# A change to a kernel

A Trainium2 kernel in raw Bass. Each change is traced through the code before it is run; then its result is given, and at the end why.

## The inputs

From the reference program:

~~~python
D_MODEL = 2048
BATCH = 1
SEQ = 1024
DEPTH = 1
D_MIX = D_MODEL
D_CONV = D_MIX // 2
CONV_GROUPS = 8
CONV_WIDTH = 31
D_SSD = D_MIX - D_CONV
SSD_HEAD_DIM = 64
SSD_HEADS = D_SSD // SSD_HEAD_DIM
SSD_GROUPS = 2
SSD_STATE = 128
SSD_CONV_WIDTH = 4
SSD_CHUNK = 128
SSD_XBC = D_SSD + 2 * SSD_GROUPS * SSD_STATE
D_IN_TOTAL = 2 * D_CONV + D_SSD + SSD_XBC + SSD_HEADS
N_EXPERTS = 32
N_EXPERT_GROUPS = 8
EXPERTS_PER_GROUP = N_EXPERTS // N_EXPERT_GROUPS
TOP_K = 2
D_EXPERT = 512
MOE_BLOCK = 128
EPS = 1e-6
kernel_name = "hymba_conformer_ssd_grouped_moe_adaln"
_drawn_inputs = setup_inputs
def setup_inputs(seed: int = 0) -> dict:
    key = jax.random.key(seed)
    ks = jax.random.split(key, 26)
    f32 = jnp.float32
    n = lambda k, s, sc: jax.random.normal(k, s, f32) * sc
    gn = SSD_GROUPS * SSD_STATE
    dt0 = jnp.exp(jax.random.uniform(ks[13], (DEPTH, SSD_HEADS), f32)
                  * (np.log(0.1) - np.log(1e-3)) + np.log(1e-3))
    return {
        "x": n(ks[0], (BATCH, SEQ, D_MODEL), 1.0),
        "c": n(ks[1], (BATCH, D_MODEL), 1.0),
        "w_mod": n(ks[2], (DEPTH, D_MODEL, 6 * D_MODEL), 0.5 * D_MODEL ** -0.5),
        "b_mod": n(ks[3], (DEPTH, 6 * D_MODEL), 0.02),
        "norm1_w": 1.0 + n(ks[4], (DEPTH, D_MODEL), 0.02),
        "w_in": n(ks[5], (DEPTH, D_MODEL, D_IN_TOTAL), D_MODEL ** -0.5),
        "conv_dw_w": n(ks[6], (DEPTH, CONV_WIDTH, D_CONV), CONV_WIDTH ** -0.5),
        "conv_dw_b": n(ks[7], (DEPTH, D_CONV), 0.02),
        "conv_ln_w": 1.0 + n(ks[8], (DEPTH, D_CONV), 0.02),
        "conv_ln_b": n(ks[9], (DEPTH, D_CONV), 0.02),
        "ssd_conv_w": n(ks[10], (DEPTH, SSD_CONV_WIDTH, SSD_XBC), SSD_CONV_WIDTH ** -0.5),
        "ssd_conv_b": n(ks[11], (DEPTH, SSD_XBC), 0.02),
        "a_log": jnp.log(jax.random.uniform(ks[12], (DEPTH, SSD_HEADS), f32, 1.0, 16.0)),
        "dt_bias": dt0 + jnp.log(-jnp.expm1(-dt0)),
        "d_skip": 1.0 + n(ks[14], (DEPTH, SSD_HEADS), 0.02),
        "ssd_norm_w": 1.0 + n(ks[15], (DEPTH, D_SSD), 0.02),
        "w_out": n(ks[16], (DEPTH, D_MIX, D_MODEL), D_MIX ** -0.5),
        "norm2_w": 1.0 + n(ks[17], (DEPTH, D_MODEL), 0.02),
        "w_router": n(ks[18], (D_MODEL, N_EXPERTS), D_MODEL ** -0.5),
        "router_bias": n(ks[19], (N_EXPERTS,), 0.01),
        "w_gate": n(ks[20], (DEPTH, N_EXPERTS, D_MODEL, D_EXPERT), D_MODEL ** -0.5),
        "w_up": n(ks[21], (DEPTH, N_EXPERTS, D_MODEL, D_EXPERT), D_MODEL ** -0.5),
        "w_down": n(ks[22], (DEPTH, N_EXPERTS, D_EXPERT, D_MODEL), D_EXPERT ** -0.5),
        "final_norm_w": 1.0 + n(ks[23], (D_MODEL,), 0.02),
    }
def setup_inputs(seed=0):
    import zlib
    import numpy as np
    out = dict(_drawn_inputs(seed))
    spreads = {}
    factors = {'norm1_w': 3.723,
     'conv_dw_b': 13.842,
     'conv_ln_w': 21.635,
     'conv_ln_b': 23.286,
     'ssd_conv_b': 10.229,
     'd_skip': 51.264,
     'ssd_norm_w': 18.681,
     'final_norm_w': 8.13,
     'norm2_w': 4.422}
    for name, (base, spread) in spreads.items():
        noise = np.random.default_rng([zlib.crc32(name.encode()), seed]).standard_normal(out[name].shape)
        drawn = base * np.exp(spread * noise) if base else spread * noise
        out[name] = __import__('jax').numpy.asarray(drawn.astype(out[name].dtype))
    for name, factor in factors.items():
        out[name] = (out[name] * factor).astype(out[name].dtype)
    return out
~~~

## The kernel

This version passes the check below. Parts that the changes do not touch are left out, as marked.

~~~python
from contextlib import ExitStack
import numpy as np
import concourse.bass as bass
from concourse import mybir
F32 = mybir.dt.float32
U32 = mybir.dt.uint32
I32 = mybir.dt.int32
F32R = mybir.dt.float32r
ALU = mybir.AluOpType
ACT = mybir.ActivationFunctionType
X = mybir.AxisListType.X
ds = bass.ds
P = 128
D = 2048
KT = D // P
SEQ = 1024
TT = SEQ // P
DC = 1024
DS = 1024
# ... lines 20 to 22 left out
XBC = DS + 4 * P
XT = XBC // P
H = 16
HD = 64
COL_G, COL_Z, COL_XBC, COL_DT = DC, 2 * DC, 2 * DC + DS, 2 * DC + DS + XBC
# ... lines 28 to 39 left out
V_TAP, V_CB, V_LNW, V_LNB, V_STAP, V_SB, V_SNW, V_D, NV = 0, 31, 32, 33, 34, 38, 39, 40, 41
class Order:
    def __init__(self, eng, sem, base=0):
        self.eng, self.sem, self.base, self.n = eng, sem, base, 0
    def __call__(self, ins):
        self.n += 1
        ins.then_inc(self.sem, 1)
        self.eng.wait_ge(self.sem, self.base + self.n)
def hybrid_layer(nc, x, c, w_mod, b_mod, norm1_w, w_in, conv_dw_w, conv_dw_b, conv_ln_w, conv_ln_b,
# ... lines 49 to 57 left out
    xbc_d = scratch("xbc_d", (XT, P, SEQ))
# ... lines 59 to 67 left out
    def sem(name):
        assert name not in sems
        sems[name] = nc.alloc_semaphore(name=name)
        return sems[name]
# ... lines 72 to 79 left out
    def bcast(v, n):
        return row_of(v).broadcast_to((P, n))
    with top:
        ps = top.enter_context(nc.psum_tensor("ps", [P, 8 * 512], F32))
# ... lines 84 to 92 left out
        vecs = sb(top, "vecs", [P, XT, NV])
# ... lines 94 to 104 left out
        NA, NB = CT, XT // 3
        EARLY, LATE, CHUNKS = 5, 6, 7
        MOD_COLS = (2 * D, 4 * D, 3 * D, 5 * D)
        with ExitStack() as st:
# ... lines 109 to 170 left out
            dx = [dd[:, TT * H * n:TT * H * (n + 1)].rearrange("p (j h) -> p j h", h=H) for n in range(8)]
            s_da, s_cs0, s_csr, s_cse, s_cst, s_dcs = (sem("da_ready"), sem("cs_summed"), sem("cs_copied"), sem("cs_exp_ready"),
# ... lines 173 to 185 left out
            s_y, s_zs, s_ys, s_ms = sem("conv_out"), sem("z_stored"), sem("y_stored"), sem("modp_stored")
            s_pad, s_dtc, s_dtt = sem("xbc_padded"), sem("dt_copied"), sem("dt_transposed")
            s_cb, s_xo, s_xs = sem("xbc_conv_done"), sem("xbc_silu"), sem("xbc_stored")
# ... lines 189 to 200 left out
            def late_rows(n):
                a = EARLY * NA + LATE * n + max(0, min(n, 9) - 3)
                return range(a, a + LATE + (3 <= n < 9) if n < XT - 1 else a)
# ... lines 204 to 228 left out
            def evacuate_x(eng, copy, j, done):
                for q in range(4):
                    eng.wait_ge(s_xtr, 4 * j + q + 1)
                    at = xt_bank(4 * j + q)
                    copy(hT[:, 4 * q:4 * q + 4, j * P:(j + 1) * P],
                         ps[:, at:at + 512].rearrange("p (a b) -> p a b", b=P)).then_inc(done, 1)
            ys_at = [h_at + 1152]
            def over(name, shape, dt=F32, size=4):
                t = nc.alloc_sbuf_tensor_at(name, shape, dt, offset=ys_at[0])
                ys_at[0] += (int(np.prod(shape[1:])) * size + 31) // 32 * 32
                return t
# ... lines 240 to 244 left out
            ys = over("ys", [P, 2, 2, TT // 2, CT, P], F32R)
            xc = over("xc", [P, 3, XT, P])
            zc = over("zc", [P, 2, CT, P])
            csb = over("csb", [P, 3, H, P])
            ee = over("ee", [P, 3, H, P])
            cbm = over("cbm", [P, 2, P])
            xd = over("xd", [P, H, HD])
            xdd = over("xdd", [P, H, HD])
            btok = over("btok", [P, 2, 2, P])
            hst = over("hst", [P, H, HD])
            snrow = over("snrow", [P, DS])
            diagd = over("diagd", [P, CT, P])
            ysj = over("ysj", [P, 512], mybir.dt.bfloat16, 2)
# ... lines 258 to 268 stand in the diff
            s_csb = [sem(f"cs_rows_loaded{b}") for b in range(3)]
            s_x5, s_x6 = sem("first_x_tiles_loaded"), sem("last_x_tile_written")
# ... lines 271 to 278 stand in the diff
            def heads(a):
                return a.rearrange("p (h d) -> p h d", d=HD)
            def per_head(a, j):
                return a[:, j, :, None].broadcast_to((P, H, HD))
# ... lines 283 to 285 left out
                return a.rearrange("p (q l) -> p q l", l=P)
            def xbc_tile(n):
                return (n + XT // 2) % XT
            def ssd_sync(sp):
# ... lines 290 to 301 stand in the diff
                        sp.wait_ge(s_zt, j - 1)
                    sp.dma_start(zc[:, j % 2, :, :], zs_d[:, :, cols].rearrange("a p n -> p a n")).then_inc(s_zl[j % 2], 16)
                sp.wait_ge(s_wu[2], 2 * (NA + NB))
                sp.wait_ge(s_xs, 16 * (XT - 1))
                LAST = xbc_tile(XT - 1)
                sp.dma_start(xc[:, 0, LAST + 1:, :], xbc_d[LAST + 1:, :, 0:P].rearrange("a p n -> p a n")).then_inc(s_ch[0], 16)
                sp.wait_ge(s_zs, 16 * NA)
                sp.wait_ge(s_cst, 16)
                load(0)
                sp.dma_start(xc[:, 0, 0:LAST, :], xbc_d[0:LAST, :, 0:P].rearrange("a p n -> p a n")).then_inc(s_x5, 16)
                sp.wait_ge(s_xs, 16 * XT)
                load(1)
                sp.wait_ge(s_ms, 16 * CHUNKS)
                sp.dma_start(snrow[:], bcast(ssd_norm_w, DS)).then_inc(s_sn, 16)
                for j in range(2, TT):
                    load(j)
                sp.wait_ge(s_cb, XT)
                for q in range(3):
                    sp.dma_start(wraw_o[:, q, :], wo_v[:, CT + q, 0:512]).then_inc(s_wo[q], 16)
            def pe_cb(pe, j):
                pe.wait_ge(s_ch[j % 3], 16 * (j // 3) + 16)
                pe.wait_ge(s_cbm, j)
                for g in range(2):
                    pe.matmul(ps[:, BANK_C + g * P:BANK_C + (g + 1) * P], xc[:, j % 3, 8 + g, :], xc[:, j % 3, 10 + g, :],
                              start=True, stop=True)
                for g in range(2):
# ... lines 328 to 344 stand in the diff
                last.then_inc(s_zt, 1)
            def pe_diag(pe, j):
                if j == 0:
                    pe.wait_ge(s_dg, CT)
                pe.wait_ge(s_xd, j + 1)
                pe.wait_ge(s_ysm, j)
                for g in range(2):
                    pe.wait_ge(s_m, 2 * j + g + 1)
                    for q in range(4 * g, 4 * g + 4):
# ... lines 354 to 361 stand in the diff
                for g in range(2):
                    last = pe.matmul(ps[:, BANK_O + 512 * g:BANK_O + 512 * g + 512], xc[:, j % 3, 10 + g, :],
                                     hst[:, 8 * g:8 * g + 8, :].rearrange("p h d -> p (h d)"), start=True, stop=True)
                last.then_inc(s_yo, 1)
# ... lines 366 to 374 stand in the diff
                m = 2 * j + g
                pe.wait_ge(s_yn, m + 1)
                pe.wait_ge(s_lo, m)
                for a in range(4):
                    last = pe.transpose(ps[:, BANK_T + a * P:BANK_T + (a + 1) * P],
                                        yn[:, j % 2, 512 * g + a * P:512 * g + (a + 1) * P], ident[:])
# ... lines 381 to 415 stand in the diff
                        act.wait_ge(s_st, j - 1)
                    act.activation(btok[:, j % 2, :, :].rearrange("p g n -> p (g n)"),
                                   ps[:, BANK_C + 2 * P:BANK_C + 4 * P], ACT.Copy).then_inc(s_bt, 1)
                def decay(j, g):
# ... lines 420 to 433 stand in the diff
                        act.wait_ge(s_ysq, 2 * j + g)
                        act.activation(ysj[:], yt[:, j % 2, 512 * g:512 * g + 512], ACT.Square,
                                       accum_out=yssq[:, j, g:g + 1]).then_inc(s_ysq, 1)
                    act.wait_ge(s_ysq, 2 * j + 2)
                    act.activation(ystd[:, j, :], yssq[:, j, :], ACT.Sqrt, bias=epsc[:], scale=1.0 / (4 * P)).then_inc(s_sd2, 1)
                def round_y(j, g):
                    act.wait_ge(s_ytr, 2 * j + g + 1)
                    act.activation(toks(0, g, j), tiles(ps[:, BANK_T:BANK_T + 512]), ACT.Copy).then_inc(s_hi, 1)
                act.wait_ge(s_wu[2], 2 * (NA + NB))
# ... lines 443 to 468 stand in the diff
                def mask(j):
                    dve.wait_ge(s_cbp, j + 1)
                    dve.wait_ge(s_bt, j + 1)
                    dve.wait_ge(s_m, 2 * j)
                    dve.tensor_tensor(cbm[:], ps[:, BANK_C:BANK_C + 2 * P].rearrange("p (g l) -> p g l", g=2),
                                      tri[:, None, :].broadcast_to((P, 2, P)), ALU.mult).then_inc(s_cbm, 1)
                    dve.wait_ge(s_cbm, j + 1)
# ... lines 476 to 485 stand in the diff
                    dve.tensor_tensor(toks(1, g, j), tiles(ps[:, BANK_T:BANK_T + 512]), toks(0, g, j).bitcast(F32),
                                      ALU.subtract).then_inc(s_lo, 1)
                dve.wait_ge(s_wu[2], 2 * (NA + NB))
# ... lines 489 to 532 stand in the diff
                @block.sync
                def _(sp):
                    for j in range(TT):
                        sp.dma_start(xin[:, j, :], x[j * P:(j + 1) * P, :]).then_inc(s_x[j], 16)
# ... lines 537 to 570 left out
                    for n in range(XT):
# ... lines 572 to 575 left out
                def _(pool):
# ... lines 577 to 593 left out
                    def store_mod(c):
                        m, turn = mod_slot((c + 1) * KT - 1)
                        pool.wait_ge(s_wm2u[m], turn + 1)
                        pool.dma_start(modp_d[c, :, :], macc2[:]).then_inc(s_ms, 16)
                    for r in range(CHUNKS * KT):
# ... lines 599 to 601 left out
                        if r == EARLY * NA + 2:
                            pool.wait_ge(s_conv, NA)
                        if turn > 0:
                            pool.wait_ge(s_wm2u[m], turn)
# ... lines 606 to 616 stand in the diff
                        return
                    k = 2 * r + 1
                    eng.wait_ge(s_wu[k % 3], 2 * it + k // 3 + 1)
                def round_w(act, k, it):
# ... lines 621 to 623 left out
                    act.activation(wih[:, s, :, :], wraw_i[:, s, :, :], ACT.Copy).then_inc(s_wr, 1)
# ... lines 625 to 679 left out
                def _(pe):
# ... lines 681 to 695 left out
                    def mod_columns(part):
                        pe.wait_ge(s_mrow, part + 1)
                        for a in range(PT):
                            at = sum_bank(part) + 2 * a
                            last = pe.matmul(ps[:, at:at + 2], mrows[:, a * P:(a + 1) * P], pick[:], start=True, stop=True)
                        last.then_inc(s_mcol, 1)
                    for j in range(TT):
                        pe.wait_ge(s_xn, j + 1)
                        for q in range(4):
                            wait_xt_bank_free(pe, 4 * j + q - 6)
                            for a in range(4):
                                t = 4 * q + a
                                at = xt_bank(4 * j + q) + a * P
                                last = pe.transpose(ps[:, at:at + P], xin[:, j, t * P:(t + 1) * P], ident[:])
# ... lines 710 to 716 left out
                        if j == TT - 2:
                            pe.wait_ge(s_vrow, 8 * 16)
                            for ct in range(XT):
# ... lines 720 to 774 left out
                    for n in range(3, XT):
# ... lines 776 to 784 left out
                def act_square(act, n, split=True):
                    act.wait_ge(s_d, n)
                    act.wait_ge(s_ys, 16 * (n - 1))
                    act.activation(sq[:], dd[:], ACT.Square).then_inc(s_sq, 1)
                    if split:
                        act.wait_ge(s_sq, n)
                        act.activation(stat_hi[:], sq[:], ACT.Copy).then_inc(s_shi, 1)
                def act_round_conv(act, n):
                    act.wait_ge(s_conv, n)
                    act.wait_ge(s_var, n - 1)
                    act.activation(stat_hi[:], acc[:], ACT.Copy).then_inc(s_ahi, 1)
                def act_sd(act, n):
                    act.wait_ge(s_var, n)
                    act.activation(sq[:], ps[:, 3072:4096], ACT.Sqrt, bias=epsc[:]).then_inc(s_sd, 1)
                def act_finish(act, n, tile):
                    act.wait_ge(s_nrm, n)
                    act.activation(sq[:], dd[:], ACT.Silu, scale=vecs[:, tile, V_LNW:V_LNW + 1].rearrange("p a b -> p (a b)"),
                                   bias=vecs[:, tile, V_LNB:V_LNB + 1].rearrange("p a b -> p (a b)")).then_inc(s_y, 1)
                    act.wait_ge(s_y, n)
                    act.dma_start(ycv_d[tile, :, :].rearrange("a p n -> (a p) n"), sq[:]).then_inc(s_ys, 16)
                def act_gates(act, it):
                    tile_done(act, 0, it)
                    act.wait_ge(s_zs, 16 * it)
                    act.activation(sg[:], ps[:, 0:1024], ACT.Sigmoid).then_inc(s_sig, 1)
                def act_z(act, it):
# ... lines 810 to 813 left out
                    act.dma_start(zs_d[ds(it, 1), :, :].rearrange("a p n -> (a p) n"), sg[:]).then_inc(s_zs, 16)
                def act_pad(act, r, it):
                    tile_done(act, r, it + NA)
                    act.wait_ge(s_cb, 3 * it + r)
                    act.activation(xpad[:, STAPS - 1:], ps[:, 1024 * r:1024 * r + 1024], ACT.Copy).then_inc(s_pad, 1)
                def act_xbc(act, r, it):
                    n = 3 * it + r
                    act.wait_ge(s_cb, n + 1)
                    act.wait_ge(s_xs, 16 * n)
                    act.activation(sg[:], acc[:], ACT.Silu).then_inc(s_xo, 1)
                    act.wait_ge(s_xo, n + 1)
                    act.dma_start(xbc_d[xbc_tile(n), :, :], sg[:]).then_inc(s_xs, 16)
                @block.scalar
                def _(act):
# ... lines 828 to 831 left out
                    rows = [(V_TAP, TAPS, DC, conv_dw_w[0]), (V_CB, 1, DC, conv_dw_b), (V_LNW, 1, DC, conv_ln_w),
                            (V_LNB, 1, DC, conv_ln_b), (V_STAP, STAPS, XBC, ssd_conv_w[0]), (V_SB, 1, XBC, ssd_conv_b),
                            (V_SNW, 1, DS, ssd_norm_w)]
# ... lines 835 to 840 left out
                    for g in range(2):
# ... lines 842 to 847 left out
                        act.activation(std[:, 4 * g:4 * g + 4], ssq[:, 4 * g:4 * g + 4], ACT.Sqrt, bias=epsc[:],
                                       scale=1.0 / D).then_inc(s_std, 1)
                    for j in range(TT):
                        if j not in EVAC_BY_VECTOR:
                            evacuate_x(act, lambda dst, src: act.activation(dst, src, ACT.Copy), j, s_xea)
                    for k in range(3):
                        round_w(act, k, 0)
                    def round_h(t):
                        act.wait_ge(s_mt, t + 1)
                        act.activation(hh[:, t, :], htmp[t % 3][:], ACT.Copy).then_inc(s_mh, 1)
# ... lines 858 to 886 left out
                    act.activation(meanr[:], ones[:], ACT.Copy, scale=1.0 / P).then_inc(s_mr, 1)
# ... lines 888 to 892 left out
                    act.wait_ge(s_zs, 16 * NA)
# ... lines 894 to 902 left out
                    act.wait_ge(s_ys, 16 * NA)
                    act.wait_ge(s_dtl, 48)
                    act.activation(wdh, wdt, ACT.Copy).then_inc(s_wdr, 1)
                    act.activation(acol[:], acol[:], ACT.Exp).then_inc(s_de, 1)
# ... lines 907 to 910 left out
                    for i in range(1, NB):
# ... lines 912 to 915 left out
                        if i == 2:
                            act.wait_ge(s_dtp, 1)
                            act.activation(sq[0:2 * H, :], ps[0:2 * H, 3072:4096], ACT.Copy).then_inc(s_dtc, 1)
# ... lines 919 to 924 left out
                        if i == 2:
                            act.wait_ge(s_dx, 1)
                            act.activation(dx[1], dx[1], ACT.Exp).then_inc(s_de, 1)
                        act_xbc(act, 1, i)
# ... lines 929 to 935 stand in the diff
                            act.activation(dx[1], dx[1], ACT.Exp).then_inc(s_cse, 1)
                            act.activation(dx[0], dx[0], ACT.Exp).then_inc(s_cse, 1)
                        act_pad(act, 2, i)
                        if i == 2:
                            act.wait_ge(s_dx, 2)
                            act.activation(dx[3], dx[2], ACT.Ln).then_inc(s_de, 1)
                        if more:
                            round_w(act, 2, NA + i + 1)
                        else:
                            act.wait_ge(s_cb, XT)
                            act.activation(xc[:, 0, xbc_tile(XT - 1), :], acc[:, 0:P], ACT.Silu).then_inc(s_x6, 1)
# ... lines 947 to 965 left out
                def dve_taps(dve, order, it, k0, k1):
                    for k in range(k0, k1):
# ... lines 968 to 972 left out
                        ins = dve.scalar_tensor_tensor(out=acc[:], in0=u[:, k:k + SEQ], scalar=vcur[:, V_TAP + k:V_TAP + k + 1],
                                                       in1=acc[:], op0=ALU.mult, op1=ALU.add)
                        if k < TAPS - 1:
                            order(ins)
                        else:
                            ins.then_inc(s_conv, 1)
                            dve.wait_ge(s_conv, it + 1)
                def dve_mod(dve, r):
                    t, (m, turn) = r % KT, mod_slot(r)
                    if t == 0 and r > 0:
                        dve.wait_ge(s_ms, 16 * (r // KT))
                    dve.wait_ge(s_wm2[m], 16 * turn + 16)
                    if t == 0:
                        ins = dve.tensor_scalar(macc2[:], mslot[m], cact[:, t:t + 1], None, ALU.mult)
                    else:
                        ins = dve.scalar_tensor_tensor(out=macc2[:], in0=mslot[m], scalar=cact[:, t:t + 1],
                                                       in1=macc2[:], op0=ALU.mult, op1=ALU.add)
                    ins.then_inc(s_wm2u[m], 1)
# ... lines 991 to 1021 left out
                def dve_xbc(dve, order, r, it):
# ... lines 1023 to 1026 left out
                    if n == XT - 1:
# ... lines 1028 to 1034 left out
                    for k in range(1, STAPS):
                        for row in rows[k - 1:k]:
                            dve_mod(dve, row)
                        ins = dve.scalar_tensor_tensor(out=acc[:], in0=xpad[:, k:k + SEQ],
                                                       scalar=vcur3[:, r, V_STAP + k:V_STAP + k + 1],
                                                       in1=acc[:], op0=ALU.mult, op1=ALU.add)
                        if k < STAPS - 1:
                            order(ins)
                    ins.then_inc(s_cb, 1)
# ... lines 1044 to 1047 left out
                def _(dve):
# ... lines 1049 to 1090 left out
                    dve.tensor_copy(vecs[:, :, 0:V_D], ps[:, 3584:3584 + XT * V_D].rearrange("p (a b) -> p a b", b=V_D)).then_inc(s_colv, 1)
                    for r in range(2):
                        dve.tensor_copy(vecs[HD * r:HD * r + HD, 0:CT, V_D],
                                        dsk[HD * r:HD * r + HD, :].rearrange("p (q r) -> p r q", r=2)[:, r, :])
# ... lines 1095 to 1135 left out
                    def dt_input():
                        dve.wait_ge(s_dtt, 1)
                        orderc(dve.tensor_tensor(v, ps[:, 3584:3584 + TT * H].rearrange("p (j h) -> p j h", h=H),
                                                 dtb[:, None, :].broadcast_to((P, TT, H)), ALU.add))
# ... lines 1140 to 1145 left out
                    def dt_finish():
# ... lines 1147 to 1154 left out
                        dve.scalar_tensor_tensor(out=da[:], in0=dtt[:], scalar=-1.0,
                                                 in1=acol[:, None, :].broadcast_to((P, TT, H)),
                                                 op0=ALU.mult, op1=ALU.mult).then_inc(s_da, 1)
                    def cs_copies():
                        dve.wait_ge(s_cs0, 1)
                        flat = lambda a: a.rearrange("p j h -> p (j h)")
# ... lines 1161 to 1167 stand in the diff
                    dve_xbc(dve, orderb, 0, 0)
                    split_w(dve, 2, NA + 1)
                    for row in late_rows(0)[3:]:
                        dve_mod(dve, row)
# ... lines 1172 to 1199 left out
                    dve.wait_ge(s_cse, 2)
# ... lines 1201 to 1208 left out
        with ExitStack() as st:
# ... lines 1210 to 1242 left out
            flat = lambda a: a.rearrange("p a b -> p (a b)")
            small = flat(da[:])
            ssq2, std2, rst2 = small[:, 0:TT], small[:, TT:2 * TT], small[:, 2 * TT:3 * TT]
            scol, bcol, crow = small[:, 32:32 + KT], small[:, 48:48 + KT], small[:, 64:64 + E]
            mcol = flat(dtt[:])
# ... lines 1248 to 1328 left out
            def place(name, shape, dt=F32, at=None):
                if at is None:
                    at = place_at[0]
                    place_at[0] += (int(np.prod(shape[1:])) * 4 + 31) // 32 * 32
                return nc.alloc_sbuf_tensor_at(name, shape, dt, offset=ys_off + at)
# ... lines 1334 to 1411 left out
            BANK_GU, BANK_D, BANK_X, BANK_H, BANK_G2 = 0, 512, 1536, 2560, 1536
# ... lines 1413 to 1420 left out
            with nc.Block() as block:
# ... lines 1422 to 1430 left out
                def logits(pe, j, ts=range(KT), part=0):
                    pe.wait_ge(s_xe, group(j, ts[-1] // 4) + 1)
                    at = lcols(j, part)
                    for t in ts:
                        last = pe.matmul(ps[:, at:at + E], x1T_tile(j)[:, t * P:(t + 1) * P], wrs[:, t, :],
# ... lines 1436 to 1495 left out
                def transpose_rows(pe, ts):
                    v = xrow[:].rearrange("p (c t) -> p t c", t=KT // 2)
                    for t in ts:
                        last = pe.transpose(ps[:, BANK_X + t * P:BANK_X + (t + 1) * P], v[:, t, :], ident[:])
# ... lines 1500 to 1667 left out
                def _(pe):
                    for g in range(PIECES):
# ... lines 1670 to 1685 left out
                        if g in SUMS:
# ... lines 1687 to 1692 left out
                            for q in range(2):
                                at = 2048 + 1024 * (c % 2) + 512 * q
# ... lines 1695 to 1700 left out
                        if g == HALF + 7:
                            pe.wait_ge(s_wrs, 2)
                            pe.matmul(ps[:, 3584:4096], ones[:], flat(wrb[:]), start=True, stop=True).then_inc(s_cm, 1)
# ... lines 1704 to 1762 left out
                def _(act):
                    for t in range(2):
                        act.dma_start(landing(t), ycv_d[t, :, :]).then_inc(s_yl[t], 16)
                    def round_y(t):
                        act.wait_ge(s_yl[t], 16)
                        for h in range(2):
                            ins = act.activation(yc[:, h, 0, :, t, :],
                                                 landing(t)[:, 512 * h:512 * h + 512].rearrange("p (j m) -> p j m", m=P), ACT.Copy)
                        ins.then_inc(s_yhi, 1)
                    def squares(b, js=range(HT)):
                        for j in js:
                            jj = HT * (b // 4) + j
                            act.wait_ge(s_res, HT * b + j + 1)
                            if b + j > 0:
                                act.wait_ge(s_sqp, HT * b + j)
                            act.activation(sqj[:], x1_tile(jj)[:, 512 * (b % 4):512 * (b % 4) + 512], ACT.Square,
                                           accum_out=ssqp[:, jj, b % 4:b % 4 + 1]).then_inc(s_sqp, 1)
                    def std(half):
                        act.wait_ge(s_sq2, half + 1)
                        act.activation(std2[:, HT * half:HT * half + HT], ssq2[:, HT * half:HT * half + HT], ACT.Sqrt,
                                       bias=epsc[:], scale=1.0 / D).then_inc(s_std2, 1)
                    def evacuate(j, q):
# ... lines 1785 to 1793 left out
                        act.activation(x1T_tile(j)[:, 512 * q:512 * q + 512], ps[:, tbank(g):tbank(g) + 512],
                                       ACT.Copy).then_inc(s_xe, 1)
                    def norm_tile(j):
# ... lines 1797 to 1801 left out
                        act.activation(h2_tile(j), x1_tile(j), ACT.Identity, scale=rst2[:, j:j + 1]).then_inc(s_h2, 1)
                    def exp_logits(half):
                        act.wait_ge(s_ls, half + 1)
                        act.activation(rex[:, HT * half:HT * half + HT, :], lsum, ACT.Exp, scale=-1.0).then_inc(s_rex, 1)
                    for g in range(PIECES):
# ... lines 1807 to 1809 left out
                        act.activation(woh[:, g % 3, :], wraw_o[:, g % 3, :], ACT.Copy).then_inc(s_wor, 1)
                        if g + 2 < CT:
                            act.dma_start(landing(g + 2), ycv_d[g + 2, :, :]).then_inc(s_yl[g + 2], 16)
                        if g == CT:
                            act.dma_start(biasr[:], row_of(router_bias).broadcast_to((P, E))).then_inc(s_bi, 16)
                        if 1 <= g <= CT:
                            round_y(g - 1)
                        for c in range(6):
# ... lines 1818 to 1823 left out
                            if c >= 2 and g == SUMS[c] + 4:
                                act.wait_ge(s_row, c + 1)
                                at = 2048 + 1024 * (c % 2)
                                act.activation(mslot[0:1, :], ps[0:1, at:at + 1024], ACT.Copy).then_inc(s_rc, 1)
# ... lines 1828 to 1846 left out
                        for j in range(HT):
                            if g == xt_piece(j) + 7:
# ... lines 1849 to 1851 left out
                                act.activation(lgt[:], ps[:, BANK_L:BANK_L + P], ACT.Copy).then_inc(s_lc, 1)
                        if g == HALF + 63:
                            act.wait_ge(s_ll, HT + 1)
                            act.activation(lgl[:].rearrange("p j m -> p (j m)"), ps[:, BANK_L:BANK_L + HT * P], ACT.Copy).then_inc(s_lc, 1)
# ... lines 1856 to 1872 left out
                    act.activation(g2row[:], ps[:, BANK_G2:BANK_G2 + HALF_ROW], ACT.Copy).then_inc(s_g2, 1)
# ... lines 1874 to 1885 left out
                    def std_last(j0, j1):
                        act.wait_ge(s_sq3, j1)
                        act.activation(rst3[:, j0:j1], ssq3[:, j0:j1], ACT.Sqrt, bias=epsc[:], scale=1.0 / D).then_inc(s_std3, 1)
# ... lines 1889 to 1903 left out
                    act.activation(prst[:], pssq[:], ACT.Sqrt, bias=epsc[:], scale=1.0 / D).then_inc(s_std3, 1)
                @block.vector
                def _(dve):
# ... lines 1907 to 1931 left out
                    def g2_row(r):
# ... lines 1933 to 1937 left out
                        if t == 0:
                            ins = dve.tensor_scalar(gacc[:], src, cact[:, 0:1], None, ALU.mult)
                        else:
                            dve.wait_ge(s_gu, r)
                            ins = dve.scalar_tensor_tensor(out=gacc[:], in0=src, scalar=cact[:, t:t + 1], in1=gacc[:],
                                                           op0=ALU.mult, op1=ALU.add)
                        ins.then_inc(s_gu, 1)
                    def columns():
                        dve.wait_ge(s_mct, 1)
                        at = lambda v: ps[:, 3072 + v * KT:3072 + (v + 1) * KT]
                        dve.tensor_copy(small[:, 96:112], at(2)).then_inc(s_col, 1)
                        dve.tensor_copy(small[:, 112:128], at(3)).then_inc(s_col, 1)
                        dve.wait_ge(s_col, 2)
                        dve.tensor_tensor(scol, at(0), small[:, 96:112], ALU.add).then_inc(s_col, 1)
                        dve.tensor_tensor(bcol, at(1), small[:, 112:128], ALU.add).then_inc(s_col, 1)
                        dve.wait_ge(s_col, 4)
                        dve.scalar_tensor_tensor(out=scol, in0=scol, scalar=1.0, in1=at(4), op0=ALU.add, op1=ALU.mult).then_inc(s_col, 1)
# ... lines 1955 to 1963 left out
                    def bias_logits(half):
# ... lines 1965 to 1967 left out
                        at = lcols(HT * half)
# ... lines 1969 to 1973 left out
                        if half == 0:
                            dve.tensor_tensor(lsum, lsum, crow[:, None, :].broadcast_to((P, HT, E)), ALU.add).then_inc(s_ls, 1)
# ... lines 1976 to 1990 left out
                    def expert_columns():
                        dve.wait_ge(s_mi, 80)
                        at = lambda v: mod_in[:, v, :].rearrange("c (h t) -> c h t", h=2)
# ... lines 1994 to 1999 left out
                    for g in range(PIECES):
# ... lines 2001 to 2004 left out
                        if 1 <= g <= CT:
                            t = g - 1
                            dve.wait_ge(s_yhi, t + 1)
                            for h in range(2):
                                ins = dve.tensor_tensor(yc[:, h, 1, :, t, :],
# ... lines 2010 to 2242 left out
~~~

## The check

Each version is built for the chip and then run in the instruction-level simulator with its race detector on. The run must end, and the outputs must be finite and agree with the reference within bounds. A version can fail by a data race, a semaphore race, a deadlock, NaN or inf, wrong values, a read of memory that it has not written, or a refusal by the build. The simulator fills memory that was never written with NaN and refuses most reads of bytes that still belong to an earlier tile.

## Change 1, to the kernel above

~~~diff
--- before.py
+++ after.py
@@ -258,11 +258,10 @@
             yssq = over("yssq", [P, TT, 2])
             ystd = over("ystd", [P, TT, 2])
             yrs = over("yrs", [P, TT, 2])
-            zt = over("zt", [P, 2, DS])
             yt = over("yt", [P, 2, DS])
             yn = over("yn", [P, 2, DS])
             assert ys_at[0] <= dd_at
-            css, ecs, elast, decs = dx[6], dx[7], dx[0], dx[1]
+            ncss, ecs, elast, decs = dx[2], dx[7], dx[0], dx[1]
             BANK_Y, BANK_O, BANK_X, BANK_C, BANK_T = 0, 1024, 2048, 3072, 3584
             s_ch = [sem(f"chunk_loaded{b}") for b in range(3)]
             s_zl = [sem(f"z_chunk_loaded{b}") for b in range(2)]
@@ -271,8 +270,8 @@
             s_sn, s_dg, s_h0 = sem("norm_w_loaded"), sem("d_diagonals_ready"), sem("state_zeroed")
             s_cbp, s_xt, s_zt, s_yo, s_st, s_ytr = (sem("cb_done"), sem("x_transposed2"), sem("z_transposed"),
                                                    sem("y_off_done"), sem("states_done"), sem("y_transposed"))
-            s_zc, s_bt, s_rel, s_ee, s_ysq, s_sd2, s_hi = (sem("z_copied"), sem("b_token_ready"), sem("decay_clipped"),
-                                                          sem("decay_ready"), sem("y_squared"), sem("y_std"), sem("y_rounded"))
+            s_yd, s_bt, s_ee, s_ysq, s_sd2, s_hi = (sem("y_diag_done"), sem("b_token_ready"), sem("decay_ready"),
+                                                    sem("y_squared"), sem("y_std"), sem("y_rounded"))
             s_a, s_b, s_hst, s_ysm, s_xd, s_xdd, s_yz, s_cbm, s_m, s_rs, s_yn, s_lo = (
                 sem("y_off_scaled"), sem("state_decayed"), sem("state_updated"), sem("y_summed"), sem("xd_ready"),
                 sem("xdd_ready"), sem("y_gated"), sem("cb_masked"), sem("m_ready"), sem("y_rstd"), sem("y_normed"), sem("y_split"))
@@ -290,12 +289,12 @@
                 def load(j):
                     cols = slice(j * P, (j + 1) * P)
                     if j >= 3:
-                        sp.wait_ge(s_rel, 2 * j - 4)
+                        sp.wait_ge(s_ee, 2 * j - 4)
                     sp.dma_start(csb[:, j % 3, :, :].rearrange("p h l -> p (h l)"),
                                  cst_d[H * j:H * j + H, :].rearrange("(a h) l -> a (h l)", a=1).broadcast_to((P, H * P))
                                  ).then_inc(s_csb[j % 3], 16)
                     if j >= 3:
-                        sp.wait_ge(s_yo, j - 2)
+                        sp.wait_ge(s_yd, j - 2)
                     if j > 0:
                         sp.dma_start(xc[:, j % 3, :, :], xbc_d[:, :, cols].rearrange("a p n -> p a n")).then_inc(s_ch[j % 3], 16)
                     if j >= 2:
@@ -328,17 +327,16 @@
                     last = pe.transpose(ps[:, BANK_C + (2 + g) * P:BANK_C + (3 + g) * P], xc[:, j % 3, 8 + g, :], ident[:])
                 last.then_inc(s_cbp, 1)
             def pe_x(pe, j):
-                pe.wait_ge(s_hst, j + 1)
                 if j == 0:
                     pe.wait_ge(s_x5, 16)
                     pe.wait_ge(s_x6, 1)
-                    pe.wait_ge(s_zc, 1)
+                else:
+                    pe.wait_ge(s_yz, j)
                 for q in range(CT):
                     last = pe.transpose(ps[:, BANK_X + q * P:BANK_X + (q + 1) * P], xc[:, j % 3, q, :], ident[:])
                 last.then_inc(s_xt, 1)
             def pe_z(pe, j):
-                if j > 0:
-                    pe.wait_ge(s_xd, j + 1)
+                pe.wait_ge(s_xd, j + 1)
                 pe.wait_ge(s_zl[j % 2], 16 * (j // 2) + 16)
                 for q in range(CT):
                     last = pe.transpose(ps[:, BANK_X + q * P:BANK_X + (q + 1) * P], zc[:, j % 2, q, :], ident[:])
@@ -354,8 +352,9 @@
                         at = BANK_Y + q * P
                         pe.matmul(ps[:, at:at + P], xc[:, j % 3, q, :], diagd[:, q, :], start=True, stop=False)
                         for r in range(2):
-                            pe.matmul(ps[:, at + r * HD:at + (r + 1) * HD], ee[:, j % 3, 2 * q + r, :], xd[:, 2 * q + r, :],
-                                      start=False, stop=(r == 1))
+                            last = pe.matmul(ps[:, at + r * HD:at + (r + 1) * HD], ee[:, j % 3, 2 * q + r, :], xd[:, 2 * q + r, :],
+                                             start=False, stop=(r == 1))
+                last.then_inc(s_yd, 1)
             def pe_off(pe, j):
                 pe.wait_ge(s_hst, j + 1)
                 pe.wait_ge(s_a, j)
@@ -366,9 +365,9 @@
             def pe_states(pe, j):
                 pe.wait_ge(s_xdd, j + 1)
                 pe.wait_ge(s_bt, j + 1)
-                pe.wait_ge(s_zc, j + 1)
+                pe.wait_ge(s_a, j + 1)
                 for g in range(2):
-                    last = pe.matmul(ps[:, BANK_X + 512 * g:BANK_X + 512 * g + 512], btok[:, j % 2, g, :],
+                    last = pe.matmul(ps[:, BANK_O + 512 * g:BANK_O + 512 * g + 512], btok[:, j % 2, g, :],
                                      xdd[:, 8 * g:8 * g + 8, :].rearrange("p h d -> p (h d)"), start=True, stop=True)
                 last.then_inc(s_st, 1)
             def pe_y(pe, j, g):
@@ -381,35 +380,25 @@
                 last.then_inc(s_ytr, 1)
             def ssd_tensor(pe):
                 pe.wait_ge(s_pad, XT)
-                pe.wait_ge(s_csr, 3)
+                pe.wait_ge(s_csr, 4)
                 pe_cb(pe, 0)
-                pe_z(pe, 0)
-                pe_cb(pe, 1)
-                pe_x(pe, 0)
-                pe_diag(pe, 0)
-                pe_off(pe, 0)
                 for j in range(TT):
+                    pe_x(pe, j)
+                    pe_off(pe, j)
+                    if j > 1:
+                        pe_y(pe, j - 2, 1)
+                    if j + 1 < TT:
+                        pe_cb(pe, j + 1)
+                    pe_z(pe, j)
+                    pe_diag(pe, j)
+                    if j + 1 < TT:
+                        pe_states(pe, j)
                     if j > 0:
-                        pe_z(pe, j)
                         pe_y(pe, j - 1, 0)
-                    pe_states(pe, j)
-                    if j + 2 < TT:
-                        pe_cb(pe, j + 2)
-                    if j + 1 < TT:
-                        pe_x(pe, j + 1)
-                    if j > 0:
-                        pe_y(pe, j - 1, 1)
-                    if j + 1 < TT:
-                        pe_diag(pe, j + 1)
-                        pe_off(pe, j + 1)
+                pe_y(pe, TT - 2, 1)
                 for g in range(2):
                     pe_y(pe, TT - 1, g)
             def ssd_scalar(act):
-                def copy_z(j):
-                    act.wait_ge(s_zt, j + 1)
-                    if j >= 2:
-                        act.wait_ge(s_yz, j - 1)
-                    act.activation(zt[:, j % 2, :], ps[:, BANK_X:BANK_X + DS], ACT.Copy).then_inc(s_zc, 1)
                 def copy_b(j):
                     act.wait_ge(s_cbp, j + 1)
                     if j >= 2:
@@ -420,14 +409,10 @@
                     if g == 0:
                         act.wait_ge(s_csb[j % 3], 16 * (j // 3) + 16)
                         if j >= 3:
-                            act.wait_ge(s_yo, j - 2)
+                            act.wait_ge(s_yd, j - 2)
                     for h in range(8 * g, 8 * g + 8):
-                        ins = act.activation(ee[:, j % 3, h, :], csb[:, j % 3, h, :], ACT.Relu, scale=-1.0,
-                                             bias=css[:, j, h:h + 1])
-                    ins.then_inc(s_rel, 1)
-                    act.wait_ge(s_rel, 2 * j + g + 1)
-                    e = ee[:, j % 3, 8 * g:8 * g + 8, :].rearrange("p h l -> p (h l)")
-                    act.activation(e, e, ACT.Exp, scale=-1.0).then_inc(s_ee, 1)
+                        ins = act.activation(ee[:, j % 3, h, :], csb[:, j % 3, h, :], ACT.Exp, bias=ncss[:, j, h:h + 1])
+                    ins.then_inc(s_ee, 1)
                 def squares(j):
                     act.wait_ge(s_yz, j + 1)
                     for g in range(2):
@@ -443,26 +428,25 @@
                 for g in range(2):
                     decay(0, g)
                 copy_b(0)
-                for s, n in ((s_zs, NA), (s_ys, NA), (s_ms, CHUNKS), (s_xs, XT), (s_cst, 1)):
-                    act.wait_ge(s, 16 * n)
-                copy_z(0)
-                copy_b(1)
-                for j in (1, 2):
-                    for g in range(2):
-                        decay(j, g)
+                for g in range(2):
+                    decay(1, g)
                 for j in range(TT):
+                    if j > 1:
+                        round_y(j - 2, 0)
                     if j > 0:
-                        copy_z(j)
-                        round_y(j - 1, 0)
-                    if j + 3 < TT:
-                        decay(j + 3, 0)
+                        squares(j - 1)
+                    if j > 1:
+                        round_y(j - 2, 1)
+                    if j + 1 < TT:
+                        copy_b(j + 1)
                     if j + 2 < TT:
-                        copy_b(j + 2)
-                    if j > 0:
-                        round_y(j - 1, 1)
-                    squares(j)
-                    if j + 3 < TT:
-                        decay(j + 3, 1)
+                        for g in range(2):
+                            decay(j + 2, g)
+                    if j == 0:
+                        act.wait_ge(s_ys, 16 * NA)
+                round_y(TT - 2, 0)
+                squares(TT - 1)
+                round_y(TT - 2, 1)
                 for g in range(2):
                     round_y(TT - 1, g)
             def ssd_vector(dve):
@@ -476,10 +460,13 @@
                     for g in range(2):
                         dve.wait_ge(s_ee, 2 * j + g + 1)
                         e = ee[:, j % 3, 8 * g:8 * g + 8, :]
-                        dve.tensor_tensor(e, e, cbm[:, g:g + 1, :].broadcast_to((P, 8, P)), ALU.mult).then_inc(s_m, 1)
+                        dve.scalar_tensor_tensor(out=e, in0=e, scalar=1.0, in1=cbm[:, g:g + 1, :].broadcast_to((P, 8, P)),
+                                                 op0=ALU.min, op1=ALU.mult).then_inc(s_m, 1)
                 def x_dt(j):
                     dve.wait_ge(s_xt, j + 1)
-                    dve.wait_ge(s_xdd, j)
+                    if j > 0:
+                        dve.wait_ge(s_xdd, j)
+                        dve.wait_ge(s_yd, j)
                     dve.tensor_tensor(xd[:], heads(ps[:, BANK_X:BANK_X + DS]), per_head(dtt, j), ALU.mult).then_inc(s_xd, 1)
                 def lower(j, g):
                     dve.wait_ge(s_hi, 2 * j + g + 1)
@@ -489,44 +476,47 @@
                 dve.memset(hst[:], 0.0).then_inc(s_hst, 1)
                 for q in range(CT):
                     dve.tensor_scalar(diagd[:, q, :], ident[:], vecs[:, q, V_D:V_D + 1], None, ALU.mult).then_inc(s_dg, 1)
-                mask(0)
-                x_dt(0)
-                mask(1)
-                for j in range(TT):
-                    y = yt[:, j % 2, :]
-                    dve.wait_ge(s_yo, j + 1)
-                    dve.tensor_tensor(heads(y), heads(ps[:, BANK_O:BANK_O + DS]), per_head(ecs, j), ALU.mult).then_inc(s_a, 1)
-                    if j + 1 < TT:
-                        dve.wait_ge(s_hst, j + 1)
-                        dve.tensor_tensor(hst[:], hst[:], per_head(elast, j), ALU.mult).then_inc(s_b, 1)
-                    dve.wait_ge(s_a, j + 1)
-                    dve.tensor_tensor(y, y, ps[:, BANK_Y:BANK_Y + DS], ALU.add).then_inc(s_ysm, 1)
-                    if j + 1 < TT:
-                        dve.wait_ge(s_st, j + 1)
-                        dve.wait_ge(s_b, j + 1)
-                        dve.tensor_tensor(hst[:], hst[:], heads(ps[:, BANK_X:BANK_X + DS]), ALU.add).then_inc(s_hst, 1)
-                    if j > 0:
-                        lower(j - 1, 0)
-                    if j + 1 < TT:
-                        x_dt(j + 1)
-                    dve.wait_ge(s_ysm, j + 1)
-                    dve.wait_ge(s_zc, j + 1)
-                    dve.tensor_tensor(y, y, zt[:, j % 2, :], ALU.mult).then_inc(s_yz, 1)
-                    if j + 2 < TT:
-                        mask(j + 2)
-                    if j > 0:
-                        lower(j - 1, 1)
+                def norm(j):
                     dve.wait_ge(s_sd2, j + 1)
                     dve.reciprocal(yrs[:, j, :], ystd[:, j, :]).then_inc(s_rs, 1)
                     dve.wait_ge(s_rs, j + 1)
                     if j == 0:
                         dve.wait_ge(s_sn, 16)
+                        for s, n in ((s_zs, NA), (s_ms, CHUNKS), (s_xs, XT)):
+                            dve.wait_ge(s, 16 * n)
                     if j >= 2:
                         dve.wait_ge(s_ytr, 2 * j - 2)
                     for g in range(2):
                         cols = slice(512 * g, 512 * g + 512)
                         dve.scalar_tensor_tensor(out=yn[:, j % 2, cols], in0=yt[:, j % 2, cols], scalar=yrs[:, j, g:g + 1],
                                                  in1=snrow[:, cols], op0=ALU.mult, op1=ALU.mult).then_inc(s_yn, 1)
+                mask(0)
+                for j in range(TT):
+                    y = yt[:, j % 2, :]
+                    if j > 1:
+                        lower(j - 2, 0)
+                    x_dt(j)
+                    dve.wait_ge(s_yo, j + 1)
+                    dve.tensor_tensor(heads(y), heads(ps[:, BANK_O:BANK_O + DS]), per_head(ecs, j), ALU.mult).then_inc(s_a, 1)
+                    if j + 1 < TT:
+                        mask(j + 1)
+                    if j > 1:
+                        lower(j - 2, 1)
+                    if j > 0:
+                        norm(j - 1)
+                    dve.wait_ge(s_a, j + 1)
+                    dve.wait_ge(s_yd, j + 1)
+                    dve.tensor_tensor(y, y, ps[:, BANK_Y:BANK_Y + DS], ALU.add).then_inc(s_ysm, 1)
+                    dve.wait_ge(s_ysm, j + 1)
+                    dve.wait_ge(s_zt, j + 1)
+                    dve.tensor_tensor(y, y, ps[:, BANK_X:BANK_X + DS], ALU.mult).then_inc(s_yz, 1)
+                    if j + 1 < TT:
+                        dve.wait_ge(s_st, j + 1)
+                        dve.wait_ge(s_b, j + 1)
+                        dve.tensor_tensor(hst[:], hst[:], heads(ps[:, BANK_O:BANK_O + DS]), ALU.add).then_inc(s_hst, 1)
+                lower(TT - 2, 0)
+                lower(TT - 2, 1)
+                norm(TT - 1)
                 for g in range(2):
                     lower(TT - 1, g)
             with nc.Block() as block:
@@ -606,11 +596,15 @@
                         pool.dma_start(mslot[m], wm2_v[:, r % KT, mod_col(r):mod_col(r) + 1024]).then_inc(s_wm2[m], 16)
                     store_mod(CHUNKS - 1)
                     pool.wait_ge(s_wu[2], 2 * (NA + NB))
-                    for j in range(TT):
+                    pool.wait_ge(s_cse, 3)
+                    for j in range(TT - 1):
                         pool.wait_ge(s_xd, j + 1)
                         if j > 0:
                             pool.wait_ge(s_st, j)
                         pool.tensor_tensor(xdd[:], xd[:], per_head(decs, j), ALU.mult).then_inc(s_xdd, 1)
+                        pool.wait_ge(s_yo, j + 1)
+                        pool.wait_ge(s_hst, j + 1)
+                        pool.tensor_tensor(hst[:], hst[:], per_head(elast, j), ALU.mult).then_inc(s_b, 1)
                 def tile_done(eng, r, it):
                     if isinstance(it, int) and it == 0:
                         eng.wait_ge(s_wu[r], 2)
@@ -929,7 +923,7 @@
                         if more:
                             round_w(act, 1, NA + i + 1)
                         if not more:
-                            act.wait_ge(s_csr, 3)
+                            act.wait_ge(s_csr, 4)
                             act.dma_start(cst_d[:, :], dx[5].rearrange("p j h -> p (j h)")).then_inc(s_cst, 16)
                             act.activation(dx[7], dx[6], ACT.Exp).then_inc(s_cse, 1)
                             act.wait_ge(s_dcs, 1)
@@ -1161,7 +1155,8 @@
                         dve.tensor_copy(flat(dx[5]), ps[:, 3328:3456]).then_inc(s_csr, 1)
                         dve.tensor_copy(flat(dx[6]), ps[:, 3072:3200]).then_inc(s_csr, 1)
                         dve.tensor_copy(flat(dx[0]), ps[:, 3200:3328]).then_inc(s_csr, 1)
-                        dve.wait_ge(s_csr, 3)
+                        dve.tensor_scalar(flat(dx[2]), ps[:, 3072:3200], -1.0, None, ALU.mult).then_inc(s_csr, 1)
+                        dve.wait_ge(s_csr, 4)
                         dve.tensor_tensor(dx[1], dx[0], dx[6], ALU.subtract).then_inc(s_dcs, 1)
                     orderc = Order(dve, o_p1c)
                     v, e, w, l, m = dx[0:5]
~~~

### Trace

1. The hunks in order.
- `zt` goes, so `yt` and `yn` each drop 8 KiB; `css` becomes `ncss = dx[2]`.
- `s_zc` and `s_rel` go; `s_yd` arrives.
- `load`: csb waits on `s_ee`, xc on `s_yd`.
- `pe_x` waits `s_yz`; `pe_z` waits `s_xd` for every j.
- `pe_diag` raises `s_yd`; `pe_states` moves to BANK_O behind `s_a`.
- The PE loop is reordered.
- `decay` is one Exp; the five store waits on ScalarE shrink to `s_ys`, and its loop is reordered.
- `mask` uses min then mult; `x_dt` adds a `s_yd` wait.
- The VectorE loop is reordered, with `norm` now a function and z read from PSUM.
- GpSimd takes the `hst` decay, runs TT-1 trips and waits `s_cse` 3.
- `s_csr` rises to 4, with a new copy into `dx[2]`.

2. Space and names. `zt` was 2*1024*4 = 8192 bytes, and nothing new is allocated, so `ys_at[0] <= dd_at` holds more easily. No printed line after the diff uses `zt`, `s_zc` or `s_rel`.

3. Who writes `ncss`? `tensor_scalar(flat(dx[2]), ps[:, 3072:3200], -1.0, ...)` raises `s_csr` to 4. ScalarE waits `s_csr` 4 before the cst store, ahead of `decay`. The earlier content of dx[2] is read by the Ln into dx[3], which feeds `da`, and `da` feeds `s_cs0`; the overwrite comes after `s_cs0`. PE waits `s_csr` 4 before BANK_C = 3072 is reused. Closed.

4. PE at j=0. `pe_cb(0)` needs chunk 0. `pe_x(0)` needs `s_x5` and `s_x6`. `pe_off(0)` needs `s_hst` 1 from the memset. `pe_cb(1)` needs `s_cbm` 1, from `mask(0)`, which waits `s_cbp` 1 and `s_bt` 1; `copy_b(0)` gives the latter. `pe_z(0)` needs `s_xd` 1, `pe_diag(0)` needs `s_m` 2. `pe_states(0)` needs `s_xdd` 1, `s_bt` 1, `s_a` 1. All are supplied by work that does not sit behind these waits.

5. VectorE at j=0 and 1. `mask(1)` needs `s_cbp` 2, `s_bt` 2, `s_ee` 4: ScalarE runs `decay(1)` before the loop and `copy_b(1)` in trip 0. The hst add needs `s_st` 1 and `s_b` 1; GpSimd gives `s_b` after `s_yo` 1 and `s_hst` 1. At j=1 `norm(0)` needs `s_sd2` 1, from `squares(0)` in ScalarE's trip 1, which only needs `s_yz` 1. PE's `pe_y(0, 0)` comes after states(1). No cycle appears.

6. Middle and end. At j=2 `lower(0, 0)` needs `s_hi` 1, from `round_y(0, 0)` at the head of ScalarE's trip 2, from `s_ytr` 1. `pe_y(0, 1)` needs `s_yn` 2, `s_lo` 1. `mask(3)` needs `copy_b(3)`, behind `round_y(0, 1)`, behind that `pe_y`; it precedes `pe_cb(3)`. At the end, `pe_y(6, 1)` needs `s_lo` 13 from `lower(6, 0)`; `norm(7)` needs `s_sd2` 8; `pe_y(7, 0)` needs `s_lo` 14. `s_xdd` and `s_b` stop at 7, and the largest wait on either is 7. No deadlock.

7. PSUM banks. BANK_X: x is read by `x_dt`, `pe_z` waits `s_xd`, VectorE multiplies by z, and `pe_x(j+1)` waits `s_yz`. BANK_O: states waits `s_a` j+1, and `pe_off(j+1)` waits `s_hst` j+2. BANK_Y: `s_yd` gates the read and `s_ysm` the next diag. BANK_C: `mask` waits `s_bt`, so ScalarE and VectorE do not overlap there. GpSimd touches only xd, xdd, hst and dx, all SBUF. The Trainium skill bars GpSimd from PSUM, and no new operand breaks that.

8. Ring buffers. csb[0] is reloaded at j=3 after `s_ee` 2, which is both halves of `decay(0)`. xc[0] is reloaded after `s_yd` 1; PE had already issued cb, x and off for chunk 0, and the Trainium skill states matmuls complete in order. ee[0] is rewritten by `decay(3)` after `s_yd` 1. yt[0] is rewritten at j=2 after `squares(0)`, whose `s_sd2` VectorE saw in `norm(0)`; the second-half read in `norm(0)` is on VectorE itself, strict FIFO, with later completed VectorE work waited on between.

9. Does dropping the store waits expose an overlaid buffer? `s_zs` and `s_ys` were already awaited by ScalarE at NA*16 before its rounding of `wdh`, and `s_x6` carries that to PE and VectorE. For `s_ms` and the last `s_xs`, `xd` and `yt` are now written before VectorE waits on them; `yn` follows the waits in `norm(0)`. Where `sg` and `macc2` lie is in omitted lines, so no overlap is shown.

10. Values in `decay`. Before: `Relu` of css - csb, then Exp with scale -1, never above 1. Now: `ACT.Exp, bias=ncss[:, j, h:h + 1]`, that is exp(cs_l - cs_s) over the full square. `da` is -dt*a, so cs falls along the chunk and the exponent is positive for l < s. How large can it get? a reaches 16; norm1_w is scaled by 3.723, so raw dt has a spread near 4 about a bias of -2 to -7. Softplus then averages some tenths, and 127 positions times about 0.3 times 8 is several hundred. fp32 exp overflows past about 88. Therefore ee receives +inf for many (l, s) pairs.

11. Does the inf reach an output? `op0=ALU.min` with 1.0 turns +inf into 1.0 before the multiply by `cbm`, whose masked entries are 0. The kept triangle has exponents at or below 0, so the result equals the earlier formula. The product is finite, and no NaN forms. The infinity stays in `ee` between ScalarE's write and VectorE's read.

12. Weighing. Slots, banks and counts close, and the overlay question rests on omitted lines. The one fact met on every schedule is that `decay` now writes +inf into SBUF where the earlier clip prevented it. Final outputs should stay finite and correct, so the outcome turns on whether infinity on the way counts. Since the failure list includes it, the forecast leans narrowly to a non-finite intermediate, first met at `decay(0, g)`.

Verdict before the run: it produces NaN or inf (chance of passing: 47 in 100).

### Result

The version produced NaN or inf.

~~~text
NonfiniteError: dt.float32@csb_69_set:[[6144, 128], [1, 128]]_acted has 824 nonfinite elements, 5.029296875%
~~~

## Trying a fix

Steps 10 and 12 found it: `decay` takes Exp of one head's 128 by 128 csb slice, row step 6144 = 3·16·128, and 824 of 16384 results, 5.029 percent, overflow. The clip must precede Exp, since `ALU.min` comes too late.

~~~diff
--- before.py
+++ after.py
@@ -262,5 +262,5 @@
             yn = over("yn", [P, 2, DS])
             assert ys_at[0] <= dd_at
-            ncss, ecs, elast, decs = dx[2], dx[7], dx[0], dx[1]
+            css, ecs, elast, decs = dx[6], dx[7], dx[0], dx[1]
             BANK_Y, BANK_O, BANK_X, BANK_C, BANK_T = 0, 1024, 2048, 3072, 3584
             s_ch = [sem(f"chunk_loaded{b}") for b in range(3)]
@@ -271,4 +271,5 @@
             s_cbp, s_xt, s_zt, s_yo, s_st, s_ytr = (sem("cb_done"), sem("x_transposed2"), sem("z_transposed"),
                                                    sem("y_off_done"), sem("states_done"), sem("y_transposed"))
+            s_rel = sem("decay_clipped")
             s_yd, s_bt, s_ee, s_ysq, s_sd2, s_hi = (sem("y_diag_done"), sem("b_token_ready"), sem("decay_ready"),
                                                     sem("y_squared"), sem("y_std"), sem("y_rounded"))
@@ -412,6 +413,10 @@
                             act.wait_ge(s_yd, j - 2)
                     for h in range(8 * g, 8 * g + 8):
-                        ins = act.activation(ee[:, j % 3, h, :], csb[:, j % 3, h, :], ACT.Exp, bias=ncss[:, j, h:h + 1])
-                    ins.then_inc(s_ee, 1)
+                        ins = act.activation(ee[:, j % 3, h, :], csb[:, j % 3, h, :], ACT.Relu, scale=-1.0,
+                                             bias=css[:, j, h:h + 1])
+                    ins.then_inc(s_rel, 1)
+                    act.wait_ge(s_rel, 2 * j + g + 1)
+                    e = ee[:, j % 3, 8 * g:8 * g + 8, :].rearrange("p h l -> p (h l)")
+                    act.activation(e, e, ACT.Exp, scale=-1.0).then_inc(s_ee, 1)
                 def squares(j):
                     act.wait_ge(s_yz, j + 1)
~~~

Relu makes the difference nonnegative, so Exp with scale -1 stays between 0 and 1. Its count 2j+g+1 follows the increments of `s_rel`, and `s_ee` still ends each half, so the csb reload remains safe. No space is added; the negated copy in dx[2] merely loses its reader. The main risk is a race the early stop hid: `xd` and `yt` are now written before the `s_ms` wait, over buffers not printed. Chance of passing: 77 in 100.

The patched version passed the check.

The run confirms that clipping before `ACT.Exp` removes the overflow; the patched version was not run on a chip. The patch cures the fault and gives up the one-pass `decay`. `ALU.min` in `mask` and the copy into `dx[2]` stay: the min now changes no value and no printed line reads the copy, but the waits for `s_csr` at 4 still count the copy's increment, so the copy cannot go without them. "over buffers not printed" is a guess at left-out lines; the run reported no race there.

## Why change 1 failed

The check's list of failures names NaN or inf, and the message shows that it counts an infinite activation result even where later lines would remove it. Before the change, `ACT.Relu` with `scale=-1.0` and `bias=css[:, j, h:h + 1]` held the argument at or above 0, so Exp with `scale=-1.0` could not exceed 1.

On a chip (not run), if VectorE's min takes 1.0 over infinity, any overflow would become 1 and the mask would zero it; on that reading only the checker objects.

The trace in hindsight. The forecast was right, and for the true cause. Step 10 decided it. Its size estimate, 127*0.3*8 = 304.8, rests on guessed averages, but any cs range well past 88 suffices.

Step 11's min argument is about the output, and the check stopped earlier. The doubt in step 12, whether a non-finite intermediate counts, is settled: it does. Step 9 rested on left-out lines (where `sg` and `macc2` lie), as did part of step 3 (the path from `dx[3]` to `s_cs0`). The patched version leaves the reordered loops and shortened store waits alone and passes, which supports steps 4 to 9 in the simulator only.

To carry over. When a change moves a clip from before an exponential to after it, bound the exponential's argument over every element computed, masked ones included, because this check refuses a non-finite activation result even if a later min and mask would remove it.
